# A change to a kernel

A Trainium2 kernel in Tile. Each change is traced through the code before it is run; then its result is given, and at the end why.

## The inputs

From the reference program:

~~~python
D_MODEL = 2048
BATCH = 1
SEQ = 256
DEPTH = 2
N_A_LAYERS = DEPTH // 2
N_B_LAYERS = DEPTH - N_A_LAYERS
SSM_GROUP = 16
SSM_GROUPS = D_MODEL // SSM_GROUP
SSM_STATE = 64
SCAN_CHUNK = 128
DT_MIN = 1e-3
DT_MAX = 1e-1
HEAD_DIM = 128
N_HEADS = D_MODEL // (2 * HEAD_DIM)
D_FF = 4 * D_MODEL
ROPE_THETA = 10000.0
Q_BLOCK = 128
EPS = 1e-6
LAMBDA_STD = 0.1
kernel_name = 's5_diffattn_yoco_hybrid'
_drawn_inputs = setup_inputs
def setup_inputs(seed: int = 0) -> dict:
    key = jax.random.key(seed)
    ks = jax.random.split(key, 32)
    f32 = jnp.float32
    D, G, N, P = D_MODEL, SSM_GROUPS, SSM_STATE, SSM_GROUP
    def nrm(k, shape, std):
        return jax.random.normal(k, shape, f32) * std
    def gain(k, shape):
        return 1.0 + 0.02 * jax.random.normal(k, shape, f32)
    n_idx = jnp.arange(N, dtype=f32)
    return {
        'x': jax.random.normal(ks[0], (BATCH, SEQ, D), f32),
        'mix_pre_g': gain(ks[1], (DEPTH, D)),
        'mix_post_g': gain(ks[2], (DEPTH, D)),
        'mlp_pre_g': gain(ks[3], (DEPTH, D)),
        'mlp_post_g': gain(ks[4], (DEPTH, D)),
        'ssm_w_in': nrm(ks[5], (N_A_LAYERS, D, D), D ** -0.5),
        'ssm_a_re': -0.5 + 0.01 * jax.random.normal(ks[6], (N_A_LAYERS, G, N), f32),
        'ssm_a_im': math.pi * n_idx + 0.01 * jax.random.normal(ks[7], (N_A_LAYERS, G, N), f32),
        'ssm_log_dt': jax.random.uniform(ks[8], (N_A_LAYERS, G), f32, math.log(DT_MIN), math.log(DT_MAX)),
        'ssm_b_re': nrm(ks[9], (N_A_LAYERS, G, N, P), (0.5 / P) ** 0.5),
        'ssm_b_im': nrm(ks[10], (N_A_LAYERS, G, N, P), (0.5 / P) ** 0.5),
        'ssm_c_re': nrm(ks[11], (N_A_LAYERS, G, P, N), (0.5 / N) ** 0.5),
        'ssm_c_im': nrm(ks[12], (N_A_LAYERS, G, P, N), (0.5 / N) ** 0.5),
        'ssm_d': nrm(ks[13], (N_A_LAYERS, D), 1.0),
        'ssm_w_glu': nrm(ks[14], (N_A_LAYERS, D, 2 * D), D ** -0.5),
        'kv_norm_g': gain(ks[15], (D,)),
        'w_kv': nrm(ks[16], (D, 2 * D), D ** -0.5),
        'attn_w_q': nrm(ks[17], (N_B_LAYERS, D, D), D ** -0.5),
        'lam_q1': nrm(ks[18], (N_B_LAYERS, HEAD_DIM), LAMBDA_STD),
        'lam_k1': nrm(ks[19], (N_B_LAYERS, HEAD_DIM), LAMBDA_STD),
        'lam_q2': nrm(ks[20], (N_B_LAYERS, HEAD_DIM), LAMBDA_STD),
        'lam_k2': nrm(ks[21], (N_B_LAYERS, HEAD_DIM), LAMBDA_STD),
        'attn_subln_g': gain(ks[22], (N_B_LAYERS, 2 * HEAD_DIM)),
        'attn_w_o': nrm(ks[23], (N_B_LAYERS, D, D), D ** -0.5),
        'mlp_w_up': nrm(ks[24], (DEPTH, D, D_FF), D ** -0.5),
        'mlp_w_down': nrm(ks[25], (DEPTH, D_FF, D), D_FF ** -0.5),
    }
def setup_inputs(seed=0):
    import zlib
    import numpy as np
    out = dict(_drawn_inputs(seed))
    spreads = {}
    factors = {'mix_pre_g': 3.195,
     'mix_post_g': 2.824,
     'mlp_pre_g': 3.263,
     'mlp_post_g': 3.559,
     'ssm_a_re': 8.0,
     'kv_norm_g': 4.644,
     'lam_k1': 8.0,
     'lam_q2': 8.0,
     'attn_subln_g': 6.137}
    for name, (base, spread) in spreads.items():
        noise = np.random.default_rng([zlib.crc32(name.encode()), seed]).standard_normal(out[name].shape)
        drawn = base * np.exp(spread * noise) if base else spread * noise
        out[name] = __import__('jax').numpy.asarray(drawn.astype(out[name].dtype))
    for name, factor in factors.items():
        out[name] = (out[name] * factor).astype(out[name].dtype)
    return out
~~~

## The kernel

This version passes the check below. Parts that the changes do not touch are left out, as marked.

~~~python
import math
from contextlib import ExitStack
import numpy as np
import concourse.bass as bass
import concourse.tile as tile
from concourse import mybir
from concourse.masks import make_identity
F32 = mybir.dt.float32
F32R = mybir.dt.float32r
I32 = mybir.dt.int32
AF = mybir.ActivationFunctionType
ALU = mybir.AluOpType
AX = mybir.AxisListType
PSUM = bass.MemoryType.PSUM
DRAM = bass.MemoryType.DRAM
MUL, ADD, SUB, MAX, MIN = ALU.mult, ALU.add, ALU.subtract, ALU.max, ALU.min
NP = 10
GLU = "6 7 8 9 0 1 15 2 14 3 13 4 12 5 11 10"
FINE = 512
NFINE = 6
GRP = 4
NADD = 5
GRPK = 4
ORDER = "P0 W W W W P1 W W W W D0 P2 D1 P3 W W W W D2 P4 D3 P5 W W W W D4 P6 D5 P7 D6 D7"
P = 128
D = 2048
L = 256
NT = D // P
G = 128
NS = 64
SG = 16
NH = 8
HD = 128
EPS = 1e-6
ROUND = 12582912.0
LAMBDA_INIT = 0.8 - 0.6 * math.exp(-0.3)
(G_MIXPRE0, G_MIXPOST0, G_MLPPRE0, G_MLPPOST0, G_MIXPRE1, G_MIXPOST1, G_MLPPRE1, G_MLPPOST1, G_KV) = range(9)
def trunk(tc, io, stop=None):
    nc = tc.nc
    V, S, T, GP = nc.vector, nc.scalar, nc.tensor, nc.gpsimd
    DMA = nc.sync
    cnt = [0]
    def nm(s):
        cnt[0] += 1
        return f"{s}_{cnt[0]}"
    def bc(ap, axis, n):
        a = ap.unsqueeze(axis)
        sh = list(a.shape)
        sh[axis] = n
        return a.broadcast_to(sh)
    def dview(ap, offset, dims):
        return bass.AP(ap.tensor, ap.offset + offset, dims)
    ctx = ExitStack()
    def pool(name, **kw):
        return ctx.enter_context(tc.tile_pool(name=name, **kw))
# ... lines 56 to 58 left out
    banks = {"m": pm_st.enter_context(tc.tile_pool(name="pm", bufs=4, space=PSUM))}
    def gbank():
        return pg.tile([P, 512], F32, name=nm("gb"), tag="g")
    def mbank():
        return banks["m"].tile([P, 512], F32, name=nm("mb"), tag="m")
    xa = cons.tile([P, NT // 2, 2 * L], F32R, name="xa")
    ident = cons.tile([P, P], F32, name="ident")
    ones = cons.tile([P, P], F32, name="ones")
    consts = cons.tile([P, 9 * NT + 8], F32, name="gains")
    gains, eps, rtok = consts[:, 0 : 9 * NT + 2], consts[:, 9 * NT + 2 : 9 * NT + 3], consts[:, 9 * NT + 4 : 9 * NT + 6]
    h = cons.tile([P, NT, L], F32, name="h")
    y = cons.tile([P, NT, L], F32, name="y")
    make_identity(nc, ident)
    V.memset(ones, 1.0)
    V.memset(eps, EPS)
    def gain(which, dt):
        return gains[:, which * NT + dt : which * NT + dt + 1]
    class Slots:
        def __init__(self):
            self.pools, self.n = {}, 0
        def set(self, name, p, k, first=False):
            if k and first:
                self.pools = {name: (p, k), **self.pools}
            elif k:
                self.pools[name] = (p, k)
            else:
                self.pools.pop(name, None)
            self.n = 0
        def next(self):
            order = [p for p, k in self.pools.values() for _ in range(k)]
            self.n += 1
            return order[(self.n - 1) % len(order)]
    def edge(p, n):
        p.tile([P, n // 4], F32, name=nm("edge"), bufs=1)
    raws, splits = Slots(), Slots()
    raws.set("main", pool("wr", bufs=2), 2)
    fine = [0]
    pinned = []
    mark = [None, None]
    def pin(skip, n):
        pinned[:] = [()] * skip + [[i.ins for i in mark]] * n
    def chunk(dram, split=True):
        raw = raws.next().tile([P, 2048], F32, name=nm("raw"), tag="raw")
        DMA.dma_start(raw, dram)
        if not split:
            return raw
        p = splits.next()
        hi = p.tile([P, 2048], F32R, name=nm("whi"), tag="whi")
        lo = p.tile([P, 2048], F32R, name=nm("wlo"), tag="wlo")
        n = 2048
        if fine[0] > 0:
            fine[0] -= 1
            n = FINE
        with ExitStack() as es:
            pin = pinned.pop(0) if pinned else ()
            for i in pin:
                es.enter_context(tc.issue_after(i))
            for c in range(0, 2048, n):
                S.copy(hi[:, c : c + n], raw[:, c : c + n])
                V.tensor_tensor(lo[:, c : c + n], raw[:, c : c + n], hi[:, c : c + n].bitcast(F32), op=SUB)
        return hi, lo
    late = {}
    def tmp(tag, n=L, bufs=None, pool_=None):
        return (pool_ or late["small"]).tile([P, n], F32, name=nm(tag), tag=tag, bufs=bufs)
    class Moving:
        def __init__(self, a, b):
            self.p = (a, b)
        def both(self, kt):
            return self.p[kt // 8][:, kt % 8, :]
        def hi(self, kt):
            return self.p[kt // 8][:, kt % 8, 0:L]
        def lo(self, kt):
            return self.p[kt // 8][:, kt % 8, L : 2 * L]
    def split_to(dst, dt, src):
        mark[0] = S.copy(dst.hi(dt), src)
        mark[1] = V.tensor_tensor(dst.lo(dt), src, dst.hi(dt).bitcast(F32), op=SUB)
    def gemm_b(jobs, x, kts, group=1, tail=1):
        i = 0
        while i < len(jobs):
            n = group if i == 0 else 1
            cur = jobs[i : i + n]
            one = [i + j >= len(jobs) - tail for j in range(len(cur))]
            i += n
            ws = [j[0]() for j in cur]
            pss = [gbank() for _ in cur]
            nk = len(kts)
            for ki, kt in enumerate(kts):
                for (hi, lo, off), ps, o in zip(ws, pss, one):
                    c = slice(off + ki * P, off + ki * P + P)
                    f, l = ki == 0, ki == nk - 1
                    if o:
                        T.matmul(ps[:, 0:L], hi[:, c], x.hi(kt), start=f, stop=False)
                        T.matmul(ps[:, 0:L], hi[:, c], x.lo(kt), start=False, stop=False)
                        T.matmul(ps[:, 0:L], lo[:, c], x.hi(kt), start=False, stop=l)
                    else:
                        T.matmul(ps, hi[:, c], x.both(kt), start=f, stop=False)
                        T.matmul(ps[:, L : 2 * L], lo[:, c], x.hi(kt), start=False, stop=l)
            for j, ps, o in zip(cur, pss, one):
                j[1]((ps, None if o else cross(ps)))
    def added(acc, out, other=None):
        ps, cr = acc
        if cr is None and other is None:
            S.copy(out, ps[:, 0:L])
        elif cr is None:
            V.tensor_tensor(out, ps[:, 0:L], other, op=ADD)
        elif other is None:
            V.tensor_tensor(out, ps[:, 0:L], cr, op=ADD)
        else:
            V.tensor_tensor(out, other, cr, op=ADD)
            V.tensor_tensor(out, out, ps[:, 0:L], op=ADD)
    def gemm_f32(jobs, x, nk):
        for get, ev in jobs:
            w, off = get()
            ps = gbank()
            for kt in range(nk):
                T.matmul(ps[:, 0:L], w[:, off + kt * P : off + kt * P + P], x[:, kt, :], start=(kt == 0), stop=(kt == nk - 1))
            ev((ps, None))
    def cross(ps):
        cr = tmp("cr", bufs=2)
        S.copy(cr, ps[:, L : 2 * L])
        return cr
    class SumSq:
        def __init__(self, which):
            self.g, self.n = which, 0
        def add(self, i, src):
            if self.n > 1:
                mark[1] = V.tensor_tensor(self.acc, self.acc, self.last, op=ADD)
            t = tmp("sq3" if self.n else "acc_sq", n=3 * L, bufs=1)[:, 0:L]
            mark[0] = S.activation(t, src, AF.Square)
            S.activation(src, src, AF.Copy, scale=gain(self.g, i))
            if self.n:
                self.last = t
            else:
                self.acc = t
            self.n += 1
        def mean_eps(self, n):
            ps = mbank()
            T.matmul(ps[:, 0:L], ones, self.acc, start=True, stop=False)
            T.matmul(ps[:, 0:L], ones, self.last, start=False, stop=True)
            return ps[:, 0:L], 1.0 / n
    class Sums3:
        def __init__(self, which):
            self.g, self.n = which, 0
        def add(self, i, src):
            if self.n > 1:
                mark[1] = V.tensor_tensor(self.acc, self.acc, self.last, op=ADD)
            t = tmp("sq3" if self.n else "acc_sq", n=3 * L, bufs=1)
            mark[0] = S.activation(t[:, 0:L], src, AF.Square)
            S.activation(src, src, AF.Copy, scale=gain(self.g, i))
            S.activation(t[:, L : 2 * L], src, AF.Square)
            V.tensor_tensor(t[:, 2 * L : 3 * L], src, h[:, i, :], op=MUL)
            if self.n:
                self.last = t
            else:
                self.acc = t
            self.n += 1
        def mean_eps(self, n):
            ps = mbank()
            T.matmul(ps[:, 0:L], ones, self.acc[:, 0:L], start=True, stop=False)
            T.matmul(ps[:, 0:L], ones, self.last[:, 0:L], start=False, stop=True)
            self.ps = mbank()
            T.matmul(self.ps, ones, self.acc[:, L : 3 * L], start=True, stop=False)
            T.matmul(self.ps, ones, self.last[:, L : 3 * L], start=False, stop=True)
            return ps[:, 0:L], 1.0 / n
        def of_h(self, r):
            t = tmp("t", bufs=2)
            V.tensor_tensor(t, self.ps[:, 0:L], r, op=MUL)
            V.scalar_tensor_tensor(t, self.ps[:, L : 2 * L], 2.0, t, op0=MUL, op1=ADD)
            V.tensor_tensor(t, t, r, op=MUL)
            V.tensor_tensor(late["hss"], late["hss"], t, op=ADD)
            V.tensor_scalar(late["hss"], late["hss"], 0.0, None, op0=MAX)
    class Known:
        def mean_eps(self, n):
            return late["hss"], 1.0 / n
    def rstd_of(sums):
        ps, scale = sums
        sd = tmp("rst", bufs=2, pool_=late["p"])
        S.activation(sd, ps, AF.Sqrt, bias=eps, scale=scale)
        r = tmp("rst", bufs=2, pool_=late["p"])
        V.reciprocal(r, sd)
        return r
    def rvar_of(sums):
        ps, scale = sums
        ms = tmp("rst", bufs=2, pool_=late["p"])
        V.tensor_scalar(ms, ps, scale, EPS, op0=MUL, op1=ADD)
        r = tmp("rst", bufs=2, pool_=late["p"])
        V.reciprocal(r, ms)
        return r
    def finish(r):
        banks = []
        for i in range(NADD):
            ps = mbank() if i < 2 else gbank()
            T.matmul(ps, ident, h[:, 2 * i : 2 * i + 2, :].rearrange("p j t -> p (j t)"), start=True, stop=False)
            banks.append(ps)
        for i in range(NT // 2):
            hv = h[:, 2 * i : 2 * i + 2, :]
            yv = y[:, 2 * i : 2 * i + 2, :]
            V.tensor_tensor(yv, yv, bc(r, 1, 2), op=MUL)
            if i < NADD:
                T.matmul(banks[i], ident, yv.rearrange("p j t -> p (j t)"), start=False, stop=True)
                S.copy(hv, banks[i].rearrange("p (j t) -> p j t", t=L))
            else:
                (V if i == NT // 2 - 1 else GP).tensor_tensor(hv, hv, yv, op=ADD)
            DMA.dma_start(io["out"][2 * i * P : 2 * i * P + 2 * P, :].rearrange("(j p) t -> p j t", p=P), hv)
    def post_norm(ss, outs):
        fine[0] = NFINE
        sums = ss.mean_eps(D)
        if outs is None:
            rp = late["hss"]
            sd = tmp("rst", bufs=2, pool_=late["p"])
            S.activation(sd, sums[0], AF.Sqrt, bias=eps, scale=sums[1])
            V.reciprocal(rp, sd)
            return finish(rp)
        r = rstd_of(sums)
        dt = 0
        for n in (1, 1) + (2,) * (NT // 2 - 1):
            hv, yv = h[:, dt : dt + n, :], y[:, dt : dt + n, :]
            V.tensor_tensor(yv, yv, bc(r, 1, n), op=MUL)
            V.tensor_tensor(hv, hv, yv, op=ADD)
            for i in range(dt, dt + n):
                for dst, gpre in outs[:1]:
                    pre(dst, i, gpre)
            dt += n
        ss.of_h(r)
        return Known()
    def pre(dst, dt, gpre):
        S.activation(dst.hi(dt), h[:, dt, :], AF.Copy, scale=gain(gpre, dt))
        V.scalar_tensor_tensor(dst.lo(dt), h[:, dt, :], gain(gpre, dt), dst.hi(dt).bitcast(F32), op0=MUL, op1=SUB)
    def s5():
        right = ExitStack()
        def rp(name, **kw):
            return right.enter_context(tc.tile_pool(name=name, side="right", **kw))
        zp = rp("z32", bufs=1)
        z32 = zp.tile([P, 8, L], F32, name="z32")
        rstd_tok = zp.tile([P, 2], F32, name="rstd_tok")
        sum_tok = zp.tile([P, 2], F32, name="sum_tok")
        tbs = ExitStack()
        tb = tbs.enter_context(tc.tile_pool(name="tb", bufs=1, side="right", reuse_waits="tile"))
        dr = rp("dr", bufs=1, space=DRAM)
        rot_scr = dr.tile([P, 2, 64, 32], F32, name="rot_scr")
        T1 = tb.tile([P, 9, G], F32, name="T1")
        T2 = tb.tile([P, 9, G], F32, name="T2")
        rho_n = tb.tile([P, 64], F32, name="rho_n")
        AR = tb.tile([P, 8, G], F32, name="AR")
        AI = tb.tile([P, 8, G], F32, name="AI")
        dd = tb.tile([P, 32, 2, SG], F32, name="dd")
        sg = ExitStack()
        ps_ = sg.enter_context(tc.tile_pool(name="sg", bufs=1, side="right", reuse_waits="tile"))
        def st(n=NS, tag=None):
            return ps_.tile([P, n], F32, name=nm("st"), tag=tag or nm("stt"))
        are, aim, ldt = st(), st(), st(1)
# ... lines 310 to 315 left out
        for q in range(4):
            parts = 4 if q == 0 else 1
            if q < 2:
                w = raws.next().tile([P, 2048], F32, name=nm("raw"), tag="raw")
# ... lines 320 to 329 left out
        def tt(o, a, b, op):
            V.tensor_tensor(o, a, b, op=op)
            return o
# ... lines 333 to 345 left out
        step = exp_acc(ldt, 1)
# ... lines 347 to 349 left out
        V.tensor_scalar(ex, lre, step, None, op0=MUL)
        V.tensor_scalar(th, aim, step, None, op0=MUL)
# ... lines 352 to 354 left out
        V.tensor_scalar(kf, t, ROUND, None, op0=SUB)
# ... lines 356 to 360 left out
        V.tensor_scalar(r, r, 0.5, None, op0=MUL)
# ... lines 362 to 366 left out
        V.scalar_tensor_tensor(sn, sn, 1.0, r, op0=ADD, op1=MUL)
# ... lines 368 to 370 left out
        V.tensor_scalar(cs, cs, 1.0, None, op0=ADD)
# ... lines 372 to 374 left out
        V.scalar_tensor_tensor(ui, sn, 2.0, cs, op0=MUL, op1=MUL)
        pw = ps_.tile([P, 9, 2, NS], F32, name="pw")
# ... lines 377 to 380 left out
        sa = ps_.tile([P, 9, NS], F32, name="sa")
        sb = ps_.tile([P, 9, NS], F32, name="sb")
        def cmul(o_re, o_im, ar, ai, br, bi, n):
            a, b = sa[:, 0:n, :], sb[:, 0:n, :]
            tt(a, ar, br, MUL)
            tt(b, ai, bi, MUL)
            tt(o_re, a, b, SUB)
            tt(a, ar, bi, MUL)
            tt(b, ai, br, MUL)
            tt(o_im, a, b, ADD)
        for src, n in ((1, 1), (2, 2), (4, 4)):
# ... lines 392 to 396 left out
        nai = ps_.tile([P, 8, NS], F32, name="nai")
        V.tensor_scalar(nai, pw[:, 0:8, 1, :], -1.0, None, op0=MUL)
        par = ps_.tile([P, 8, 2, 2, NS], F32, name="par")
# ... lines 400 to 402 left out
        for dst, o in ((AR, 0), (AI, 1)):
# ... lines 404 to 423 left out
        Bt = ps_.tile([P, 9, 3, NS], F32, name="Bt")
# ... lines 425 to 432 left out
        for dst, o in ((T1, 0), (T2, 1)):
# ... lines 434 to 439 left out
        for k in range(3):
# ... lines 441 to 450 left out
            else:
                u8 = ps_.tile([P, 3, 2, NS], F32, name="u8")
# ... lines 453 to 456 left out
        ps = mbank()
        for i in range(3):
            T.transpose(ps[:, i * P : i * P + P], u8[:, i].rearrange("p r n -> p (r n)"), ident)
        up = ps_.tile([P, 5, 2, 64], F32, name="up")
# ... lines 461 to 465 left out
        rot = ps_.tile([P, 2, 64, 32], F32, name="rot")
        ra = ps_.tile([P, 64, 16], F32, name="ra")
        rb = ps_.tile([P, 64, 16], F32, name="rb")
# ... lines 469 to 489 left out
        pat = ps_.tile([P, 2, SG], F32, name="pat")
        dskip = ps_.tile([P, 32, SG], F32, name="dskip")
# ... lines 492 to 496 left out
        V.tensor_tensor(dd, bc(dskip, 2, 2), bc(pat, 1, 32), op=MUL)
        sg.close()
        uns = ExitStack()
        un = uns.enter_context(tc.tile_pool(name="un", bufs=2, side="right", reuse_waits="tile"))
        rho_t = [un.tile([P, 2, 8, 32], F32, name=nm("rho"), tag=f"rho{i}", bufs=1) for i in range(2)]
        STt = [un.tile([P, 2, 2, 4, 32], F32, name=nm("STt"), tag=f"ST{i}", bufs=1) for i in range(2)]
# ... lines 503 to 505 left out
        Mt = [un.tile([P, 16, 8, SG], F32, name=nm("M"), tag=f"M{i}", bufs=1) for i in range(2)]
        E01 = [un.tile([P, 16, 3, SG], F32, name=nm("E01"), tag=f"E01{i}", bufs=1) for i in range(2)]
# ... lines 508 to 510 left out
        def ut(tag, shape, bufs=None):
            return un.tile([P] + list(shape), F32, name=nm(tag), tag=tag, bufs=bufs)
        us = {}
        z2 = Moving(xa, None)
        def token_stats():
            for e in range(2):
                xt = y[:, 8 * e : 8 * e + 8, :].rearrange("p a b -> p (a b)")
                DMA.dma_start(xt, io["x_tok"][:, e * D : e * D + D])
                S.activation(xt, xt, AF.Square, accum_out=sum_tok[:, e : e + 1])
            V.tensor_scalar(rstd_tok, sum_tok, 1.0 / D, EPS, op0=MUL, op1=ADD)
            S.activation(rstd_tok, rstd_tok, AF.Sqrt)
            V.reciprocal(rstd_tok, rstd_tok)
# ... lines 523 to 542 left out
        held = {}
        def prep(hh):
# ... lines 545 to 552 left out
            for jj in range(2):
# ... lines 554 to 561 left out
                E = ut("E", [8, P], bufs=3)
# ... lines 563 to 568 left out
                F = ut("F", [8, 9, SG], bufs=4)
# ... lines 570 to 583 left out
            M = Mt[par]
# ... lines 585 to 589 left out
        def data(hh):
# ... lines 591 to 622 left out
            ST = STt[par]
# ... lines 624 to 649 left out
        def x_sums():
            dg = late["p"].tile([P, 2, L], F32, name="dg", tag="rope", bufs=1)[:, :, 0:P]
            for e in range(2):
                S.mul(dg[:, e, :], ident, sum_tok[:, e : e + 1])
            o = late["hss"].rearrange("p (c t e) -> p t e c", t=4, e=2)
            for e in range(2):
                for th in range(4):
                    T.matmul(o[:, 3 - th, 1 - e, :], ones, dg[:, e, 32 * th : 32 * th + 32], start=True, stop=True)
        def glu(ss):
            acc_v = [y[:, i, :] for i in range(NP)]
            acc_g = [y[:, NT - 1 - i, :] if i < NT - NP else h[:, i + NT - NP, :] for i in range(NP)]
            def reload(k0, k1):
                GP.dma_start(h[:, k0:k1, :], io["xN"][:, k0 * L : k1 * L].rearrange("p (k t) -> p k t", t=L))
            def pair(i):
                full = i >= NP
                box = {}
                def get(vg):
                    if full:
                        return chunk(io["w_glu"][2 * i + 1 - vg]) + (0,)
                    if not box:
                        box["w"] = chunk(io["w_glu"][NP + i])
                    return box["w"][0:2] + (1024 * vg,)
                def ev_g(ps):
                    t = box["g"] = tmp("t", bufs=2)
                    if ps[1] is None:
                        S.activation(t, ps[0][:, 0:L], AF.Sigmoid)
                    else:
                        added(ps, t, None if full else acc_g[i])
                        S.activation(t, t, AF.Sigmoid)
                    if i == order[-1]:
                        S.activation(rstd_tok[:, 0:1], t[:, 0:1], AF.Sqrt)
                def ev_v(ps):
                    o = y[:, i, :].rearrange("p (c t) -> p t c", t=8)
                    if ps[1] is None:
                        t = ps[0][:, 0:L]
                    else:
                        t = tmp("t", bufs=2)
                        added(ps, t, None if full else acc_v[i])
                    V.tensor_tensor(o, t.rearrange("p (t c) -> p t c", c=32), box["g"].rearrange("p (t c) -> p t c", c=32), op=MUL)
                    ss.add(i, y[:, i, :])
                return [(lambda: get(1), ev_g), (lambda: get(0), ev_v)]
            first = []
            for i in range(NP):
                box = {}
                def get(vg, i=i, box=box):
                    if not box:
                        box["w"] = chunk(io["w_glu"][i], split=False)
                    return box["w"], 1024 * vg
                first.append((lambda f=get: f(0), lambda ps, i=i: added(ps, acc_v[i])))
                first.append((lambda f=get: f(1), lambda ps, i=i: added(ps, acc_g[i])))
            gemm_f32(first, z32, 8)
            x_sums()
            for k0 in (0, 4, 8):
                reload(k0, min(k0 + 4, 2 * (NT - NP)))
            raws.set("gx", gx, 2, first=True)
            splits.set("gx", gx, 2, first=True)
            for dt in range(8):
                split_to(z1, dt, z32[:, dt, :])
            order = [int(i) for i in GLU.split()]
            for n, i in enumerate(order):
                gemm_b(pair(i), zz, list(range(NT) if i >= NP else range(8, NT)), tail=2 if i == order[-1] else 0)
                if n == 2 * NP - NT - 1:
                    reload(2 * (NT - NP), NT)
        from itertools import chain
        ws = chain(*(w_in_block(b) for b in range(4)))
        for o in ORDER.split():
            if o == "W":
                next(ws)
            elif o[0] == "P":
                prep(int(o[1]))
            else:
                data(int(o[1]))
        uns.close()
        tbs.close()
        late["small"] = pool("small", bufs=2)
        wa = pool("wa", bufs=2)
        splits.set("main", wa, 2)
        late["p"] = pool("late", bufs=2)
        edge(late["p"], 32)
        late["xb"] = late["p"].tile([P, NT // 2, 2 * L], F32R, name="xb", bufs=1)
        z1 = Moving(late["xb"], None)
        zz = Moving(late["xb"], xa)
        pm_st.close()
        banks["m"] = pool("pm2", bufs=3, space=PSUM)
        late["hss"] = pool("ph", bufs=1, space=PSUM).tile([P, L], F32, name="hss")
        edge(rp("gxe", bufs=1), 64)
        gx = rp("gx", bufs=2, reuse_waits="tile")
        ss = Sums3(G_MIXPOST0)
        glu(ss)
        raws.set("gx", None, 0)
        splits.set("gx", None, 0)
        right.close()
        return ss
    def mlp(layer, x, a, r2_of, ss_out, group):
        for f in range(4):
            jobs = []
            for i in range(NT):
                def get(i=i, f=f):
                    return chunk(io[f"w_up{layer}"][f * NT + i]) + (0,)
                def ev(ps, i=i):
                    t = tmp("t", bufs=2)
                    if ps[1] is None:
                        src = ps[0][:, 0:L]
                        V.scalar_tensor_tensor(t, src, 0.0, r2_of(), op0=MAX, op1=MUL)
                        V.scalar_tensor_tensor(t, src, 0.0, t, op0=MAX, op1=MUL)
                    else:
                        added(ps, t)
                        V.scalar_tensor_tensor(t, t, 0.0, t, op0=MAX, op1=MUL)
                        V.tensor_tensor(t, t, r2_of(), op=MUL)
                    split_to(a, i, t)
                jobs.append((get, ev))
            gemm_b(jobs, x, list(range(NT)), group=group if f == 0 else 1)
            pin(1, 1)
            jobs = []
            for i in range(NT):
                def get(i=i, f=f):
                    return chunk(io[f"w_down{layer}"][f * NT + i]) + (0,)
                def ev(ps, i=i, f=f):
                    added(ps, y[:, i, :], y[:, i, :] if f else None)
                    if f == 3:
                        ss_out.add(i, y[:, i, :])
                jobs.append((get, ev))
            fine[0] = max(fine[0], 6)
            gemm_b(jobs, a, list(range(NT)))
    class Rope:
        def __init__(self, ss):
            self.ss = ss
            self.t = late["p"].tile([P, 2, L], F32, name="rope", tag="rope", bufs=1)
            DMA.dma_start(self.t, io["rope"].rearrange("p (i t) -> p i t", i=2))
            self.tok = None
        def ready(self):
            if self.tok is None:
                r = rstd_of(self.ss.mean_eps(D))
                self.cs, self.sn = self.t[:, 0, :], self.t[:, 1, :]
                V.tensor_tensor(self.cs, self.cs, r, op=MUL)
                V.tensor_tensor(self.sn, self.sn, r, op=MUL)
                ps = mbank()
                for i in range(2):
                    T.transpose(ps[:, i * P : i * P + P], r[:, i * P : i * P + P], ident)
                self.tok = rtok
                S.copy(self.tok, ps[:, 0 : 2 * P].rearrange("p (a b) -> p a b", b=P)[:, :, 0])
        def evac(self, acc, dst):
            self.ready()
            t = tmp("t", bufs=2)
            added(acc, t)
            m = tmp("t", bufs=2)
            V.tensor_tensor(m[0:64], t[64:128], self.sn[64:128], op=MUL)
            V.tensor_tensor(m[64:128], t[0:64], self.sn[0:64], op=MUL)
            V.tensor_tensor(t, t, self.cs, op=MUL)
            V.tensor_tensor(dst, t, m, op=ADD)
    def k_jobs(rope, kT):
        return [
            (lambda i=i: chunk(io["w_k"][i]) + (0,), lambda acc, i=i: rope.evac(acc, kT[:, i, :]))
            for i in range(NT)
        ]
    def attention(rope, kT, xkv, xq, o_s, pa):
        mask = pa.tile([P, P], F32, name="mask", bufs=1)
        lamv = pa.tile([P, 4, HD], F32, name="lamv", tag="osq", bufs=1)
        DMA.dma_start(mask, io["mask"])
        DMA.dma_start(lamv, dview(io["lamv"], 0, [[0, P], [HD, 4], [1, HD]]))
        d1 = pa.tile([P, 2], F32, name="d1", bufs=1)
        lp = pa.tile([P, 2, HD], F32, name="lp", tag="oo", bufs=2)
        V.tensor_tensor(lp, lamv[:, 0:2, :], lamv[:, 2:4, :], op=MUL)
        V.reduce_sum(d1, lp, axis=AX.X)
        S.activation(d1, d1, AF.Exp)
        lam = pa.tile([P, 1], F32, name="lam", bufs=1)
        V.scalar_tensor_tensor(lam, d1[:, 0:1], LAMBDA_INIT, d1[:, 1:2], op0=ADD, op1=SUB)
        gsub = pa.tile([P, 2], F32, name="gsub", bufs=1)
        V.tensor_scalar(gsub, gains[:, 9 * NT : 9 * NT + 2], 1.0 - LAMBDA_INIT, None, op0=MUL)
        for dt in range(NT):
            pre(xq, dt, G_MIXPRE1)
        scale = HD ** -0.5
        qts, pTs = {}, {}
        pend = []
        def softmax(hd):
            pr = []
            for m in range(2):
                qt = qts[2 * hd + m]
                kt_ = kT[:, 2 * hd + m, :]
                ps = mbank()
                T.matmul(ps[:, 0:P], qt[:, 0:P], kt_[:, 0:P], start=True, stop=True)
                T.matmul(ps[:, P : P + L], qt[:, P:L], kt_, start=True, stop=True)
                if m == 0:
                    s = pTs[hd] = pa.tile([P, 3 * P], F32, name=nm("pT"), tag=f"pT{hd}", bufs=1)
                else:
                    s = tmp("s", n=384, bufs=2, pool_=pa)
                V.tensor_tensor(s[:, 0:P], ps[:, 0:P], mask, op=ADD)
                V.tensor_tensor(s[:, 2 * P : 3 * P], ps[:, 2 * P : 3 * P], mask, op=ADD)
                S.copy(s[:, P : 2 * P], ps[:, P : 2 * P])
                mx = tmp("mx", n=2, bufs=2, pool_=pa)
                V.reduce_max(mx[:, 0:1], s[:, 0:P], axis=AX.X)
                V.reduce_max(mx[:, 1:2], s[:, P : 3 * P], axis=AX.X)
                V.tensor_scalar(mx, mx, -scale, None, op0=MUL)
                sm = tmp("sm", n=2, bufs=4, pool_=pa)
                S.activation(s[:, 0:P], s[:, 0:P], AF.Exp, bias=mx[:, 0:1], scale=scale, accum_out=sm[:, 0:1])
                S.activation(s[:, P : 3 * P], s[:, P : 3 * P], AF.Exp, bias=mx[:, 1:2], scale=scale, accum_out=sm[:, 1:2])
                V.reciprocal(sm, sm)
                if m == 1:
                    V.tensor_scalar(sm, sm, lam, None, op0=MUL)
# ... lines 849 to 854 left out
        def turn(hd, s1):
            pt = mbank()
            for i in range(3):
                T.transpose(pt[:, i * P : i * P + P], s1[:, i * P : i * P + P], ident)
            S.copy(s1, pt[:, 0 : 3 * P])
        def output(hd, v):
            pT = pTs[hd]
            po = mbank()
            for et in range(2):
                c = slice((hd % 2) * L + et * P, (hd % 2) * L + et * P + P)
                T.matmul(po[:, et * L : et * L + L], v[:, 0, c], pT[:, 0:L], start=True, stop=False)
                T.matmul(po[:, et * L + P : et * L + L], v[:, 1, c], pT[:, L : 3 * P], start=False, stop=True)
            sq = tmp("osq", n=512, bufs=1, pool_=pa)
            S.activation(sq, po, AF.Square)
            pn = mbank()
            for et in range(2):
                T.matmul(pn[:, 0:L], ones, sq[:, et * L : et * L + L], start=(et == 0), stop=(et == 1))
            rr = rstd_of((pn[:, 0:L], 1.0 / (2 * HD)))
            for et in range(2):
                oo = tmp("oo", bufs=2, pool_=pa)
                V.scalar_tensor_tensor(oo, po[:, et * L : et * L + L], gsub[:, et : et + 1], rr, op0=MUL, op1=MUL)
                split_to(o_s, 2 * hd + et, oo)
        jobs = []
        for i in range(NT):
            def ev(acc, i=i):
                qts[i] = tmp("qt", bufs=3, pool_=pa)
                while pend and i >= 2 * pend[0][0] + 5:
                    turn(*pend.pop(0))
                rope.evac(acc, qts[i])
                if i % 2 == 0 and i:
                    softmax(i // 2 - 1)
                if i == NT - 1:
                    softmax(NH - 1)
            jobs.append((lambda i=i: chunk(io["w_q"][i]) + (0,), ev))
        gemm_b(jobs, xq, list(range(NT)))
        while pend:
            turn(*pend.pop(0))
        for nb in range(4):
            pss = [gbank(), gbank()]
            for kq in range(4):
                hi, lo = chunk(io["w_v"][nb * 4 + kq])
                for k4 in range(4):
                    kt = 4 * kq + k4
                    c = slice(k4 * 512, k4 * 512 + 512)
                    for e in range(2):
                        xh = xkv.hi(kt)[:, e * P : e * P + P]
                        xl = xkv.lo(kt)[:, e * P : e * P + P]
                        T.matmul(pss[e], xh, hi[:, c], start=(kt == 0), stop=False)
                        T.matmul(pss[e], xh, lo[:, c], start=False, stop=False)
                        T.matmul(pss[e], xl, hi[:, c], start=False, stop=(kt == 15))
            v = pa.tile([P, 2, 512], F32, name=nm("v"), tag="v", bufs=2)
            for e in range(2):
                S.activation(v[:, e, :], pss[e], AF.Copy, scale=rope.tok[:, e : e + 1])
            for hd in (2 * nb, 2 * nb + 1):
                output(hd, v)
    def w_o(o_s):
        ss_o = Sums3(G_MIXPOST1)
        jobs = []
        for i in range(NT):
            def ev(acc, i=i):
                added(acc, y[:, i, :])
                ss_o.add(i, y[:, i, :])
            jobs.append((lambda i=i: chunk(io["w_o"][i]) + (0,), ev))
        gemm_b(jobs, o_s, list(range(NT)), group=2)
        return ss_o
    def r2_maker(ss):
        box = {}
        def f():
            if "r" not in box:
                box["r"] = rvar_of(ss.mean_eps(D))
            return box["r"]
        return f
    def dump(ap2d):
        n = ap2d.shape[1]
        DMA.dma_start(io["out"][0:P, 0:n], ap2d)
    def dump3(t):
        for dt in range(NT):
            DMA.dma_start(io["out"][dt * P : dt * P + P, :], t[:, dt, :])
    ss = s5()
    if stop == "mix0":
        dump3(y)
        ctx.close()
        return
    big1 = Moving(xa, late["xb"])
    def open_big(name):
        st = ExitStack()
        p = st.enter_context(tc.tile_pool(name=name, bufs=1, side="right", reuse_waits="tile"))
        x = Moving(*(p.tile([P, NT // 2, 2 * L], F32R, name=nm("x2")) for _ in range(2)))
        edge(p, 96)
        return st, x
    def with_extra(nb, name):
        st = ExitStack()
        edge(st.enter_context(tc.tile_pool(name=name + "e", bufs=1, side="right")), 32)
        splits.set("x", st.enter_context(tc.tile_pool(name=name, bufs=nb, side="right", reuse_waits="tile")), nb)
        st.callback(lambda: splits.set("x", None, 0))
        return st
    bs, big2 = open_big("big2a")
    ex = with_extra(3, "wb0")
    ss = post_norm(ss, [(big1, G_MLPPRE0)])
    if stop == "h1":
        dump3(h)
        ex.close()
        bs.close()
        ctx.close()
        return
    ss_m = Sums3(G_MLPPOST0)
    mlp(0, big1, big2, r2_maker(ss), ss_m, group=GRP)
    rope = Rope(None)
    rope.ss = post_norm(ss_m, [(big1, G_KV)])
    if stop == "h2":
        dump3(h)
        ex.close()
        bs.close()
        ctx.close()
        return
    kj = k_jobs(rope, y)
    gemm_b(kj[:5], big1, list(range(NT)), group=GRPK, tail=0)
    ex.close()
    bs.close()
    bs, big2 = open_big("big2b")
    ex = with_extra(1, "wb1")
    gemm_b(kj[5:], big1, list(range(NT)), tail=0)
    pa_st = ExitStack()
    pa = pa_st.enter_context(tc.tile_pool(name="pa", bufs=2, side="right", reuse_waits="tile"))
    attention(rope, y, big1, big2, big2, pa)
    pa_st.close()
    ex.close()
    ex = with_extra(3, "wb2")
    ss = w_o(big2)
    ss = post_norm(ss, [(big1, G_MLPPRE1)])
    if stop == "h3":
        dump3(h)
        ex.close()
        bs.close()
        ctx.close()
        return
    ss_m = SumSq(G_MLPPOST1)
    mlp(1, big1, big2, r2_maker(ss), ss_m, group=GRP)
    post_norm(ss_m, None)
    ex.close()
    bs.close()
    ctx.close()
def lay_b(w, f=1):
    K, N = w.shape
    a = w.reshape(f, NT, P, N // P, P).transpose(0, 3, 2, 1, 4)
    return np.ascontiguousarray(a).reshape(f * (N // P), P, 2048)
def lay_a(w):
    N = w.shape[1]
    a = w.reshape(4, 4, P, N // 512, 512).transpose(3, 0, 2, 1, 4)
    return np.ascontiguousarray(a).reshape(N // 512 * 4, P, 2048)
def col(g):
    return g.reshape(-1, P).T
# ... lines 1007 to 1050 left out
def kernel(**inputs):
# ... lines 1052 to 1057 left out
    for name, a in lay.items():
        arrays[f"in_{name}_dram"] = a
        io[name] = nc.dram_tensor(f"in_{name}_dram", a.shape, mybir.dt.from_np(a.dtype), kind="ExternalInput").ap()
    io["out"] = nc.dram_tensor("out_0_dram", (D, L), F32, kind="ExternalOutput").ap()
# ... lines 1062 to 1066 left out
~~~

## The check

Each version is built for the chip and then run in the instruction-level simulator with its race detector on. The run must end, and the outputs must be finite and agree with the reference within bounds. A version can fail by a data race, a semaphore race, a deadlock, NaN or inf, wrong values, a read of memory that it has not written, or a refusal by the build. The simulator fills memory that was never written with NaN and refuses most reads of bytes that still belong to an earlier tile. Tile gives a tile its slot at its first write; tiles of one tag take their slots in the order in which the code first writes them, while other ready work may be reordered; a deadlock over slots is found when the kernel is built.

## Change 1, to the kernel above

~~~diff
--- before.py
+++ after.py
@@ -20,6 +20,7 @@
 NFINE = 6
 GRP = 4
 NADD = 5
+FILL = 3, 2
 GRPK = 4
 ORDER = "P0 W W W W P1 W W W W D0 P2 D1 P3 W W W W D2 P4 D3 P5 W W W W D4 P6 D5 P7 D6 D7"
 P = 128
@@ -95,8 +96,14 @@
     fine = [0]
     pinned = []
     mark = [None, None]
-    def pin(skip, n):
-        pinned[:] = [()] * skip + [[i.ins for i in mark]] * n
+    ends = [None]
+    def pin(skip, *steps):
+        pinned[:] = [()] * skip + [[[i.ins for i in b] for b in a] for a in steps]
+    def behind(*ins):
+        es = ExitStack()
+        for i in ins:
+            es.enter_context(tc.issue_after(i))
+        return es
     def chunk(dram, split=True):
         raw = raws.next().tile([P, 2048], F32, name=nm("raw"), tag="raw")
         DMA.dma_start(raw, dram)
@@ -109,11 +116,9 @@
         if fine[0] > 0:
             fine[0] -= 1
             n = FINE
-        with ExitStack() as es:
-            pin = pinned.pop(0) if pinned else ()
-            for i in pin:
-                es.enter_context(tc.issue_after(i))
-            for c in range(0, 2048, n):
+        pin = pinned.pop(0) if pinned else ()
+        for k, c in enumerate(range(0, 2048, n)):
+            with behind(*(pin[min(k, len(pin) - 1)] if pin else ())):
                 S.copy(hi[:, c : c + n], raw[:, c : c + n])
                 V.tensor_tensor(lo[:, c : c + n], raw[:, c : c + n], hi[:, c : c + n].bitcast(F32), op=SUB)
         return hi, lo
@@ -143,13 +148,20 @@
             pss = [gbank() for _ in cur]
             nk = len(kts)
             for ki, kt in enumerate(kts):
+                if ki == 0 and n > 1:
+                    for (hi, lo, off), ps in zip(ws, pss):
+                        T.matmul(ps[:, 0:L], hi[:, off : off + P], x.hi(kt), start=True, stop=False)
+                        T.matmul(ps[:, L : 2 * L], lo[:, off : off + P], x.hi(kt), start=False, stop=False)
+                    for (hi, lo, off), ps in zip(ws, pss):
+                        T.matmul(ps[:, L : 2 * L], hi[:, off : off + P], x.lo(kt), start=False, stop=False)
+                    continue
                 for (hi, lo, off), ps, o in zip(ws, pss, one):
                     c = slice(off + ki * P, off + ki * P + P)
                     f, l = ki == 0, ki == nk - 1
                     if o:
                         T.matmul(ps[:, 0:L], hi[:, c], x.hi(kt), start=f, stop=False)
                         T.matmul(ps[:, 0:L], hi[:, c], x.lo(kt), start=False, stop=False)
-                        T.matmul(ps[:, 0:L], lo[:, c], x.hi(kt), start=False, stop=l)
+                        ends[0] = T.matmul(ps[:, 0:L], lo[:, c], x.hi(kt), start=False, stop=l)
                     else:
                         T.matmul(ps, hi[:, c], x.both(kt), start=f, stop=False)
                         T.matmul(ps[:, L : 2 * L], lo[:, c], x.hi(kt), start=False, stop=l)
@@ -177,51 +189,63 @@
         cr = tmp("cr", bufs=2)
         S.copy(cr, ps[:, L : 2 * L])
         return cr
-    class SumSq:
-        def __init__(self, which):
-            self.g, self.n = which, 0
-        def add(self, i, src):
+    class Sums:
+        def __init__(self, which, three=True):
+            self.g, self.n, self.three = which, 0, three
+        def add(self, i, src, of=None):
+            w = 3 * L if self.three else L
             if self.n > 1:
                 mark[1] = V.tensor_tensor(self.acc, self.acc, self.last, op=ADD)
-            t = tmp("sq3" if self.n else "acc_sq", n=3 * L, bufs=1)[:, 0:L]
-            mark[0] = S.activation(t, src, AF.Square)
-            S.activation(src, src, AF.Copy, scale=gain(self.g, i))
+            t = tmp("sq3" if self.n else "acc_sq", n=3 * L, bufs=1)[:, 0:w]
+            mark[0] = S.activation(t[:, 0:L], src if of is None else of, AF.Square)
             if self.n:
                 self.last = t
             else:
                 self.acc = t
             self.n += 1
-        def mean_eps(self, n):
-            ps = mbank()
-            T.matmul(ps[:, 0:L], ones, self.acc, start=True, stop=False)
-            T.matmul(ps[:, 0:L], ones, self.last, start=False, stop=True)
-            return ps[:, 0:L], 1.0 / n
-    class Sums3:
-        def __init__(self, which):
-            self.g, self.n = which, 0
-        def add(self, i, src):
-            if self.n > 1:
-                mark[1] = V.tensor_tensor(self.acc, self.acc, self.last, op=ADD)
-            t = tmp("sq3" if self.n else "acc_sq", n=3 * L, bufs=1)
-            mark[0] = S.activation(t[:, 0:L], src, AF.Square)
-            S.activation(src, src, AF.Copy, scale=gain(self.g, i))
-            S.activation(t[:, L : 2 * L], src, AF.Square)
-            V.tensor_tensor(t[:, 2 * L : 3 * L], src, h[:, i, :], op=MUL)
-            if self.n:
-                self.last = t
+            def rest():
+                S.activation(src, src if of is None else of, AF.Copy, scale=gain(self.g, i))
+                if self.three:
+                    S.activation(t[:, L : 2 * L], src, AF.Square)
+                    V.tensor_tensor(t[:, 2 * L : 3 * L], src, h[:, i, :], op=MUL)
+            if self.n == NT:
+                self.rest = rest
             else:
-                self.acc = t
-            self.n += 1
-        def mean_eps(self, n):
-            ps = mbank()
-            T.matmul(ps[:, 0:L], ones, self.acc[:, 0:L], start=True, stop=False)
-            T.matmul(ps[:, 0:L], ones, self.last[:, 0:L], start=False, stop=True)
-            self.ps = mbank()
-            T.matmul(self.ps, ones, self.acc[:, L : 3 * L], start=True, stop=False)
+                rest()
+        def scale(self):
+            s, r = mbank(), mbank()
+            def fill(n):
+                for _ in range(n):
+                    T.matmul(r[:, L : L + P], ident, ones, start=True, stop=True)
+            def sums(src, last):
+                for e in range(2):
+                    i = T.matmul(s[:, e : e + 1], src[:, e * P : e * P + P], ones[:, 0:1], start=not last and e == 0, stop=last and e == 1)
+                return i
+            with behind(ends[0].ins):
+                fill(FILL[0])
+                i = sums(self.acc, False)
+            with behind(i.ins):
+                i = sums(self.last, True)
+            with behind(i.ins):
+                fill(FILL[1])
+            rt = late["p"].tile([P, 4], F32, name=nm("rt"), tag="rt", bufs=1)
+            self.root = S.activation(rt[:, 0:2], s[:, 0:2], AF.Sqrt, bias=eps, scale=1.0 / D)
+            V.reciprocal(rt[:, 2:4], rt[:, 0:2])
+            for e in range(2):
+                i = T.matmul(r[:, e * P : e * P + P], rt[:, 2 + e : 3 + e].broadcast_to([P, P]), ident, start=True, stop=True)
+            if self.three:
+                self.ps = mbank()
+                with behind(i.ins):
+                    T.matmul(self.ps, ones, self.acc[:, L : 3 * L], start=True, stop=False)
+            return r[:, 0:L]
+        def end(self):
+            self.rest()
             T.matmul(self.ps, ones, self.last[:, L : 3 * L], start=False, stop=True)
-            return ps[:, 0:L], 1.0 / n
         def of_h(self, r):
             t = tmp("t", bufs=2)
+            rs = tmp("rst", bufs=2, pool_=late["p"])
+            S.copy(rs, r)
+            r = rs
             V.tensor_tensor(t, self.ps[:, 0:L], r, op=MUL)
             V.scalar_tensor_tensor(t, self.ps[:, L : 2 * L], 2.0, t, op0=MUL, op1=ADD)
             V.tensor_tensor(t, t, r, op=MUL)
@@ -260,30 +284,39 @@
             else:
                 (V if i == NT // 2 - 1 else GP).tensor_tensor(hv, hv, yv, op=ADD)
             DMA.dma_start(io["out"][2 * i * P : 2 * i * P + 2 * P, :].rearrange("(j p) t -> p j t", p=P), hv)
-    def post_norm(ss, outs):
+    def post_norm(ss, outs, late_split):
         fine[0] = NFINE
-        sums = ss.mean_eps(D)
+        r = ss.scale()
         if outs is None:
-            rp = late["hss"]
-            sd = tmp("rst", bufs=2, pool_=late["p"])
-            S.activation(sd, sums[0], AF.Sqrt, bias=eps, scale=sums[1])
-            V.reciprocal(rp, sd)
-            return finish(rp)
-        r = rstd_of(sums)
-        dt = 0
-        for n in (1, 1) + (2,) * (NT // 2 - 1):
-            hv, yv = h[:, dt : dt + n, :], y[:, dt : dt + n, :]
-            V.tensor_tensor(yv, yv, bc(r, 1, n), op=MUL)
-            V.tensor_tensor(hv, hv, yv, op=ADD)
-            for i in range(dt, dt + n):
-                for dst, gpre in outs[:1]:
-                    pre(dst, i, gpre)
-            dt += n
+            ss.rest()
+            return finish(r)
+        def ym(dt, n):
+            return V.tensor_tensor(y[:, dt : dt + n, :], y[:, dt : dt + n, :], bc(r, 1, n), op=MUL)
+        def hm(dt, n):
+            return V.tensor_tensor(h[:, dt : dt + n, :], h[:, dt : dt + n, :], y[:, dt : dt + n, :], op=ADD)
+        ym(0, 1)
+        i = hm(0, 1)
+        with behind(i.ins):
+            i = ym(1, 1)
+        hi0, lo0 = pre(outs[0], 0, outs[1])
+        with behind(lo0.ins):
+            h1 = hm(1, 1)
+        hi1, lo1 = pre(outs[0], 1, outs[1])
+        step = [(hi1, lo1)]
+        pin(3, [(ss.root, h1)] + step if late_split else [], step)
+        with behind(hi1.ins, lo1.ins):
+            ss.end()
+            for dt in range(2, NT, 2):
+                ym(dt, 2)
+                hm(dt, 2)
+                for k in (dt, dt + 1):
+                    mark[:] = pre(outs[0], k, outs[1])
         ss.of_h(r)
         return Known()
     def pre(dst, dt, gpre):
-        S.activation(dst.hi(dt), h[:, dt, :], AF.Copy, scale=gain(gpre, dt))
-        V.scalar_tensor_tensor(dst.lo(dt), h[:, dt, :], gain(gpre, dt), dst.hi(dt).bitcast(F32), op0=MUL, op1=SUB)
+        a = S.activation(dst.hi(dt), h[:, dt, :], AF.Copy, scale=gain(gpre, dt))
+        b = V.scalar_tensor_tensor(dst.lo(dt), h[:, dt, :], gain(gpre, dt), dst.hi(dt).bitcast(F32), op0=MUL, op1=SUB)
+        return a, b
     def s5():
         right = ExitStack()
         def rp(name, **kw):
@@ -734,7 +767,7 @@
         late["hss"] = pool("ph", bufs=1, space=PSUM).tile([P, L], F32, name="hss")
         edge(rp("gxe", bufs=1), 64)
         gx = rp("gx", bufs=2, reuse_waits="tile")
-        ss = Sums3(G_MIXPOST0)
+        ss = Sums(G_MIXPOST0)
         glu(ss)
         raws.set("gx", None, 0)
         splits.set("gx", None, 0)
@@ -759,7 +792,7 @@
                     split_to(a, i, t)
                 jobs.append((get, ev))
             gemm_b(jobs, x, list(range(NT)), group=group if f == 0 else 1)
-            pin(1, 1)
+            pin(1, [mark])
             jobs = []
             for i in range(NT):
                 def get(i=i, f=f):
@@ -802,7 +835,7 @@
             (lambda i=i: chunk(io["w_k"][i]) + (0,), lambda acc, i=i: rope.evac(acc, kT[:, i, :]))
             for i in range(NT)
         ]
-    def attention(rope, kT, xkv, xq, o_s, pa):
+    def attention(rope, kT, xkv, xq, o_s, pa, joined):
         mask = pa.tile([P, P], F32, name="mask", bufs=1)
         lamv = pa.tile([P, 4, HD], F32, name="lamv", tag="osq", bufs=1)
         DMA.dma_start(mask, io["mask"])
@@ -816,8 +849,9 @@
         V.scalar_tensor_tensor(lam, d1[:, 0:1], LAMBDA_INIT, d1[:, 1:2], op0=ADD, op1=SUB)
         gsub = pa.tile([P, 2], F32, name="gsub", bufs=1)
         V.tensor_scalar(gsub, gains[:, 9 * NT : 9 * NT + 2], 1.0 - LAMBDA_INIT, None, op0=MUL)
-        for dt in range(NT):
-            pre(xq, dt, G_MIXPRE1)
+        with behind(*joined):
+            for dt in range(NT):
+                pre(xq, dt, G_MIXPRE1)
         scale = HD ** -0.5
         qts, pTs = {}, {}
         pend = []
@@ -908,12 +942,15 @@
             for hd in (2 * nb, 2 * nb + 1):
                 output(hd, v)
     def w_o(o_s):
-        ss_o = Sums3(G_MIXPOST1)
+        ss_o = Sums(G_MIXPOST1)
         jobs = []
         for i in range(NT):
             def ev(acc, i=i):
-                added(acc, y[:, i, :])
-                ss_o.add(i, y[:, i, :])
+                if acc[1] is None:
+                    ss_o.add(i, y[:, i, :], of=acc[0][:, 0:L])
+                else:
+                    added(acc, y[:, i, :])
+                    ss_o.add(i, y[:, i, :])
             jobs.append((lambda i=i: chunk(io["w_o"][i]) + (0,), ev))
         gemm_b(jobs, o_s, list(range(NT)), group=2)
         return ss_o
@@ -950,17 +987,18 @@
         return st
     bs, big2 = open_big("big2a")
     ex = with_extra(3, "wb0")
-    ss = post_norm(ss, [(big1, G_MLPPRE0)])
+    ss = post_norm(ss, (big1, G_MLPPRE0), True)
     if stop == "h1":
         dump3(h)
         ex.close()
         bs.close()
         ctx.close()
         return
-    ss_m = Sums3(G_MLPPOST0)
+    ss_m = Sums(G_MLPPOST0)
     mlp(0, big1, big2, r2_maker(ss), ss_m, group=GRP)
     rope = Rope(None)
-    rope.ss = post_norm(ss_m, [(big1, G_KV)])
+    rope.ss = post_norm(ss_m, (big1, G_KV), False)
+    joined = [i.ins for i in mark]
     if stop == "h2":
         dump3(h)
         ex.close()
@@ -976,21 +1014,21 @@
     gemm_b(kj[5:], big1, list(range(NT)), tail=0)
     pa_st = ExitStack()
     pa = pa_st.enter_context(tc.tile_pool(name="pa", bufs=2, side="right", reuse_waits="tile"))
-    attention(rope, y, big1, big2, big2, pa)
+    attention(rope, y, big1, big2, big2, pa, joined)
     pa_st.close()
     ex.close()
     ex = with_extra(3, "wb2")
     ss = w_o(big2)
-    ss = post_norm(ss, [(big1, G_MLPPRE1)])
+    ss = post_norm(ss, (big1, G_MLPPRE1), True)
     if stop == "h3":
         dump3(h)
         ex.close()
         bs.close()
         ctx.close()
         return
-    ss_m = SumSq(G_MLPPOST1)
+    ss_m = Sums(G_MLPPOST1, three=False)
     mlp(1, big1, big2, r2_maker(ss), ss_m, group=GRP)
-    post_norm(ss_m, None)
+    post_norm(ss_m, None, False)
     ex.close()
     bs.close()
     ctx.close()
~~~

### Trace

1. The hunks in order.
- `FILL = 3, 2`: a new constant.
- `ends`, variadic `pin`, `behind`: lists of instruction lists, and an ExitStack of `issue_after` blocks.
- `chunk`: one pin entry per split piece.
- `gemm_b`: `ki == 0` of a group becomes three matmuls per bank, and `ends[0]` is recorded.
- `Sums` replaces `SumSq` and `Sums3`. It defers `rest`, adds `scale` (PSUM tiles `s`, `r`, `self.ps`, SBUF tile `rt`) and `end`; `of_h` copies `r`.
- `post_norm` is reordered, `r` is now in PSUM, and `pre` returns its pair.
- Callers change: `s5`, `mlp`, `attention` (`joined`), `w_o` (`of=`), and the top level.

2. `behind` and `pin`. `behind` enters `issue_after` blocks on a stack that the `with` closes; with no arguments the stack is empty. `pin(3, [(ss.root, h1)] + step, step)` gives `[(), (), (), [[root,h1],[hi1,lo1]], [[hi1,lo1]]]`. The fourth chunk has n = 512: piece 0 uses index 0, pieces 1 to 3 use `min(k, 1)` = 1. With `late_split` False the fourth entry is `[]`, which is falsy and adds no edge. `pin(1, [mark])` gives `[(), [[mark0, mark1]]]`, matching the old skip and count. The shapes agree.

3. Could an added edge close a cycle? Each one points to an instruction traced earlier, among them `root`, `h1`, `hi1`, `lo1`, `ends[0]`, `joined`. `root` needs only the sums of the finished gemm, and `hi1` and `lo1` need only `r`. None needs a later weight chunk. `splits` has 2 + 3 = 5 entries at these points, so four grouped chunks and a fifth have slots. No backward wait appears.

4. The edges are NoSync. Do they stand in for a data dependency? `hm(1,1)` behind `lo0`, `ym(1,1)` behind `hm(0,1)`, and chunk splits behind `root`/`h1` share no bytes with their targets. `pre(xq, ...)` writes big2b while `joined` wrote big1. The tracked dependencies are untouched.

5. `gemm_b` at `ki == 0`, group 4. First `ps[:, 0:L]` gets hi·x.hi with `start=True`, which clears the written-bits of the whole 2 KiB bank. Then `ps[:, L:2L]` gets lo·x.hi without start: bits clear, so it overwrites. Then hi·x.lo adds there. The totals equal the old ones. Could the lo matmul issue before the start? Both write one bank of one tile, and Tile keeps such matmuls in traced order, so the earlier-traced start goes first. Columns are `off:off+P`, which is `ki = 0`. Does a group contain a tail job whose form differs? Groups are the first 4 of 16, 4 of 5 with `tail=0`, and 2 of 16; none reaches the tail.

6. `ends[0]` before first use: `glu` runs its last pair with `tail=2`, so the `o` branch sets it before the first `post_norm`. `mlp` and `w_o` use `tail=1`, whose final matmul resets it.

7. `scale`, values. `s[:, e:e+1]` = src[:, eP:eP+P].T @ ones[:, 0:1], so partition m holds the sum for token eP+m. The acc pass starts at e = 0 only; e = 1 finds its column's bits clear and overwrites. The last pass adds to both. After 16 adds, `acc` holds 15 terms and `last` the sixteenth, so all are counted. `rt[:, 0:2]` is the root, `rt[:, 2:4]` its reciprocal. The third matmul has stationary [k, m] = rt[k] with the identity moving, so every partition gets rt[n] in column eP+n. All operands are F32 in SBUF. The step-0 stationary is an ordinary element step along a partition. The second `start` clears bits, not the first half's data, as the Trainium skill's PSUM page states.

8. Fills write `r[:, 256:384]`, which nothing reads, using initialised `ident` and `ones`. They share a bank with the real `r`, but precede it in the trace on the same engine, and Tile serialises same-bank pairs between engines. A late fill would clear only bits. No conflict arises.

9. PSUM slots: pm2 has 3. `s`, `r`, `self.ps` take all three. `Rope.ready` needs one and gets `s` after `root` has read it. In `finish` there is no `self.ps`: the first bank takes the third slot, the second waits for `s`, while `r` keeps its own to the last `ym`-like multiply. No wait loops.

10. Deferred `rest`. At n == 16 the square is taken before the gain, and `rest` scales `src` later. In `glu` the last of `GLU` is 10; elsewhere 15. Before `ss.end()`, `post_norm` touches tiles 0 and 1 only, so y and h of tile 10 or 15 are still old when `rest` multiplies by `h[:, i, :]`. Then `hm(dt, 2)` follows. In the final case `ss.rest()` runs before `finish`. `last[:, L:3L]` is written in `rest` before the closing matmul, and `acc[:, L:3L]` is complete since earlier rests ran at once. With `three=False` the width is L throughout and `of_h` is not called.

11. `w_o` with `of`: only i = 15 has `acc[1] is None`. Square and Copy both read the gbank, and Copy is the first write of this y[:, 15] value, before `ym(14, 2)`. That bank stays held until `rest`; the next group of four may wait for it, but `rest` depends on `hi1`, not on that group. This closes without a deadlock.

12. PSUM operands. `ym` takes y from SBUF and `r` from PSUM: one PSUM input. `of_h` would have had two (`self.ps` and `r`), but `S.copy(rs, r)` moves `r` to SBUF. The `hss` add has one. `finish` gives GpSimd only hv and yv. The Trainium skill's limit of one PSUM tensor input is kept.

13. Space at wb0, per partition in bytes: xa, h, y 49152; ident and ones 1024; consts 608; wr 16384; small 10240 (t, cr, acc_sq, sq3); wa 32768; late 20512; big2 with edge 32864; wb with edge 49184. The sum is 212736. The limit is about 212,800, leaving under 100. `rt` is 16 bytes, or 32 padded. It fits, unless left-out pools (lines 56 to 58) hold more; those are not judged.

14. Parts of `attention`, `softmax` and `w_in_block` are left out; the diff alters only printed lines. Every remaining `mean_eps` caller (`r2_maker`, `Rope`) receives `Known`, and no printed line still names `SumSq` or `Sums3`.

15. No fault was found. The riskiest new access is the deferred read of `h[:, i, :]` and of the gbank in `rest`, closed by `ss.end()` being traced before `ym(2, 2)` and `hm(2, 2)`. What remains is the narrow space margin and unseen builder checks. The forecast is a pass.

Verdict before the run: it passes the check (chance of passing: 86 in 100).

### Result

The version passed the check.

## Why change 1 passed

A near version deadlocked:

~~~text
DeadlockException: Deadlock detected!
Tile sq3_444_2944 (needed by I-2945, InstActivation from kernel.py::200) is waiting for a slot of tag 'sq3' of pool 'small' (bufs=1); all of that tag's slots are held by sq3_434_2889.
Tile raw_579_3989 (needed by I-3990, InstDMACopy from kernel.py::109) is waiting for a slot of tag 'raw' of pool 'wr' (bufs=2); all of that tag's slots are held by raw_556_3752, raw_573_3936.
If the tiles on a line above must be live at the same time, raise bufs= for their tag or give some of them another tag.
  line 1100, in kernel: with _tile.TileContext(nc) as tc:
~~~

From that version to this one:

~~~diff
--- before.py
+++ after.py
@@ -152,5 +152,5 @@
                     for (hi, lo, off), ps in zip(ws, pss):
                         T.matmul(ps[:, 0:L], hi[:, off : off + P], x.hi(kt), start=True, stop=False)
-                        T.matmul(ps[:, L : 2 * L], lo[:, off : off + P], x.hi(kt), start=True, stop=False)
+                        T.matmul(ps[:, L : 2 * L], lo[:, off : off + P], x.hi(kt), start=False, stop=False)
                     for (hi, lo, off), ps in zip(ws, pss):
                         T.matmul(ps[:, L : 2 * L], hi[:, off : off + P], x.lo(kt), start=False, stop=False)
@@ -209,5 +209,5 @@
                     S.activation(t[:, L : 2 * L], src, AF.Square)
                     V.tensor_tensor(t[:, 2 * L : 3 * L], src, h[:, i, :], op=MUL)
-            if i == NT - 1:
+            if self.n == NT:
                 self.rest = rest
             else:
@@ -220,5 +220,5 @@
             def sums(src, last):
                 for e in range(2):
-                    i = T.matmul(s[:, e : e + 1], src[:, e * P : e * P + P], ones[:, 0:1], start=not last, stop=last)
+                    i = T.matmul(s[:, e : e + 1], src[:, e * P : e * P + P], ones[:, 0:1], start=not last and e == 0, stop=last and e == 1)
                 return i
             with behind(ends[0].ins):
~~~

The deferral in `Sums.add` could most easily have broken. `tmp("sq3" if self.n else "acc_sq", n=3 * L, bufs=1)` leaves one `sq3` slot for every add after the first. A tile whose `rest` is postponed keeps that slot at least until the accesses of `rest`, which in `glu`'s case are traced only in `ss.end()`, have run. Only the final add may be postponed, and `if self.n == NT`, tested after `self.n += 1`, selects exactly it.

The near version tested `i == NT - 1`. `glu` follows `GLU`, where 15 is seventh and 10 is last. So tile 15 was postponed with nine adds to come, and the eighth add needed a new `sq3` while the seventh's was held for its `rest`, which stands behind `hi1` and `lo1`; these need `r`, and `r` needs the sums over all the adds. The message says this: `sq3_444_2944` waits and `sq3_434_2889` holds the only slot. The message does not name `glu`, but only there is 15 not last, so only there do the two tests differ. The `raw` line is likely knock-on.

The other two differing lines were traced but never simulated, since the build stopped first. By the Trainium skill's PSUM page, a `start=True` clears the whole bank's written-bits. In `gemm_b` it would drop the first product of `ps[:, 0:L]`, and in `sums` the `acc` part of column 0 (not run). In the passing version each bank in these two places starts only once, before its sums are complete. Space and the other slots also held in the run.

On a chip. No chip run of this version is shown, and a pass in the simulator leaves that open.

The trace in hindsight. Step 10 decided it: the deferral at n == 16, "In `glu` the last of `GLU` is 10", and the order of `ss.end()` before the later multiplies. Steps 5 and 7 close the two start flags. Step 10 does not test the single `sq3` slot that the deferred tile holds, which is where the near version broke; step 9 counts PSUM slots only.

The sum in step 13 recounts to 212736, with under 100 left. It leaves out any further pool in the unprinted lines, as the step itself says; the build's success settles that the space suffices. The pass also settles the doubt about builder checks.

To carry over. When work on a single-buffered tile is deferred until after a loop and placed behind something that needs the later trips, check that the condition picks the last trip in the order the loop really takes, not the highest index, because the next trip needs that slot.
